# A change to a kernel

A Trainium2 kernel in Tile for eight cores. Each change is traced through the code before it is run; then its result is given, and at the end why.

## The inputs

From the reference program:

~~~python
D_MODEL = 2048
BATCH = 1
SEQ = 256
DEPTH = 1
MIX_WIDTH = D_MODEL
POOL_WIDTH = MIX_WIDTH // 2
RWKV_WIDTH = MIX_WIDTH - POOL_WIDTH
POOL_WINDOWS = (2, 4, 8, 16)
N_POOL_GROUPS = len(POOL_WINDOWS)
POOL_GROUP = POOL_WIDTH // N_POOL_GROUPS
HEAD_SIZE = 64
N_RWKV_HEADS = RWKV_WIDTH // HEAD_SIZE
D_DECAY_LORA = 64
D_AAA_LORA = 64
D_MV_LORA = 32
D_GATE_LORA = 160
D_FF = 4 * D_MODEL
D_PLE = 256
NORM_EPS = 1e-6
GN_EPS = 64e-5
SHIFT_WIDTH = 3 * RWKV_WIDTH + D_DECAY_LORA + D_AAA_LORA + D_GATE_LORA
IN_WIDTH = POOL_WIDTH + SHIFT_WIDTH
kernel_name = "hymba_pool_rwkv7_hybrid"
_drawn_inputs = setup_float32
def setup_float32(seed: int = 0) -> dict:
    key = jax.random.key(0)
    ks = iter(jax.random.split(key, 40))
    f32 = jnp.float32
    def nrm(shape, scale):
        return jax.random.normal(next(ks), shape, f32) * scale
    def unif(shape, lo, hi):
        return jax.random.uniform(next(ks), shape, f32, minval=lo, maxval=hi)
    L, Lm1, D, R = DEPTH, DEPTH - 1, D_MODEL, RWKV_WIDTH
    return {
        "x": nrm((BATCH, SEQ, D), 1.0),
        "p": nrm((DEPTH, BATCH, SEQ, D_PLE), 1.0),
        "attn_norm": 1.0 + nrm((L, D), 0.02),
        "w_in": nrm((L, D, IN_WIDTH), D ** -0.5),
        "mu_shift": unif((L, SHIFT_WIDTH), 0.0, 1.0),
        "w_vres_dn": nrm((Lm1, D, D_MV_LORA), D ** -0.5),
        "mu_vres": unif((Lm1, D_MV_LORA), 0.0, 1.0),
        "v0": nrm((Lm1, R), 0.5),
        "v_up": nrm((Lm1, D_MV_LORA, R), D_MV_LORA ** -0.5),
        "pool_w": nrm((L, N_POOL_GROUPS, POOL_GROUP, POOL_GROUP), POOL_GROUP ** -0.5),
        "pool_scale": 0.5 + nrm((L, POOL_WIDTH), 0.1),
        "w0": unif((L, R), -4.0, 1.0),
        "w_up": nrm((L, D_DECAY_LORA, R), D_DECAY_LORA ** -0.5),
        "a0": nrm((L, R), 0.3),
        "a_up": nrm((L, D_AAA_LORA, R), D_AAA_LORA ** -0.5),
        "g_up": nrm((L, D_GATE_LORA, R), D_GATE_LORA ** -0.5),
        "k_k": 0.85 + nrm((L, R), 0.05),
        "k_a": 1.0 + nrm((L, R), 0.05),
        "r_k": nrm((L, N_RWKV_HEADS, HEAD_SIZE), 0.1),
        "gn_g": 1.0 + nrm((L, R), 0.02),
        "gn_b": nrm((L, R), 0.02),
        "w_out": nrm((L, MIX_WIDTH, D), MIX_WIDTH ** -0.5),
        "mlp_norm": 1.0 + nrm((L, D), 0.02),
        "w_ffn_up": nrm((L, D, D_FF), D ** -0.5),
        "w_ffn_down": nrm((L, D_FF, D), D_FF ** -0.5),
        "ple_norm": 1.0 + nrm((L, D), 0.02),
        "w_ple_gate": nrm((L, D, D), D ** -0.5),
        "w_ple_proj": nrm((L, D_PLE, D), D_PLE ** -0.5),
        "final_norm": 1.0 + nrm((D,), 0.02),
    }
def setup_float32(seed=0):
    import zlib
    import numpy as np
    out = dict(_drawn_inputs(seed))
    spreads = {}
    factors = {'attn_norm': 3.654,
     'k_k': 47.686,
     'k_a': 2.773,
     'gn_g': 155.484,
     'gn_b': 165.842,
     'mlp_norm': 10.407,
     'ple_norm': 200.0,
     'final_norm': 20.332,
     'p': 8.0,
     'pool_scale': 6.216,
     'w_ple_gate': 8.0,
     'w_ple_proj': 8.0}
    for name, (base, spread) in spreads.items():
        noise = np.random.default_rng([zlib.crc32(name.encode()), seed]).standard_normal(out[name].shape)
        drawn = base * np.exp(spread * noise) if base else spread * noise
        out[name] = __import__('jax').numpy.asarray(drawn.astype(out[name].dtype))
    for name, factor in factors.items():
        out[name] = (out[name] * factor).astype(out[name].dtype)
    return out
def setup_inputs():
    return {k: jnp.asarray(v).astype(jnp.bfloat16) for k, v in setup_float32(0).items()}
~~~

## The kernel

This version passes the check below. Parts that the changes do not touch are left out, as marked.

~~~python
import math
import ml_dtypes
import numpy as np
import concourse.bass as bass
from concourse import mybir
ALL = ("core_a", "core_b", "hbm")
AF = mybir.ActivationFunctionType
OP = mybir.AluOpType
BF = mybir.dt.bfloat16
F32 = mybir.dt.float32
def input_shard_spec():
    spec = {
# ... lines 13 to 26 left out
def _masks():
    t = np.arange(64)
    row, col = t[:, None], t[None, :]
# ... lines 30 to 43 left out
def _const_pack():
    ms = _masks()
    ident = np.eye(128, dtype=np.float32)
# ... lines 47 to 67 left out
def kernel(tc, ins, outs):
# ... lines 69 to 71 left out
    with tc.sbuf_pool(name="sb", bufs=1) as sb, tc.psum_pool(name="pp", bufs=1) as pp:
        cnt = [0]
        def T(shape, dt=BF, name=None, tag=None):
            cnt[0] += 1
            if name is None and tuple(shape)[1:] == (256,) and dt == F32:
                return sb.tile(shape, dt, name=f"t{cnt[0]}", tag="tf", bufs=7)
            if name is None and tuple(shape) == (128, 4, 64) and dt == BF:
                return sb.tile(shape, dt, name=f"t{cnt[0]}", tag="m4", bufs=16)
            if name is None and tuple(shape) == (128, 4, 128) and dt == F32:
                return sb.tile(shape, dt, name=f"t{cnt[0]}", tag="rl", bufs=2)
            if tag is not None:
                return sb.tile(shape, dt, name=name, tag=tag, bufs=1)
            return sb.tile(shape, dt, name=name or f"t{cnt[0]}")
        def PS(dt=F32):
            cnt[0] += 1
            t = pp.tile([128, 512], F32, name=f"ps{cnt[0]}", tag="ps", bufs=7)
            return t[:] if dt == F32 else t[:].bitcast(BF)
        V, A, PE = nc.vector, nc.scalar, nc.tensor
        lall = T([36, 8, 256], name="lall")
        poolall = T([128, 8, 256], name="poolall")
        rwall = [T([128, 8, 128], name=f"rwall{h}") for h in range(2)]
        finall = [T([128, 8, 257], name=f"finall{h}") for h in range(2)]
        x1all = [f[:, :, 0:256] for f in finall]
        sq1all = T([8, 256], F32, name="sq1all")
        xT = T([128, 16, 256], name="xT")
        xTv = xT[:].rearrange("p (h j r) t -> p h j (r t)", h=2, j=2)
        dall = [[xTv[:, h, j].rearrange("p (r t) -> p r t", r=8) for j in range(2)] for h in range(2)]
        x2w = T([128, 2, 16, 128], name="x2w")
        x2all = [[x2w[:, h, 8 * j:8 * j + 8, :] for j in range(2)] for h in range(2)]
        rall = T([128, 8, 1], F32, name="rall")
        sq2all = [T([128, 8, 1], F32, name=f"sq2all{h}") for h in range(2)]
        shared = [rall, lall, poolall, *rwall, *finall, sq1all, xT, x2w, *sq2all]
        with tc.collective(replica_groups=G8, shared_outs=[s[:] for s in shared], sems=20) as cc, tc.manual_schedule():
            semi = [0]
            def send(dst, src, pat="R p f -> S p R f", kind="repeat"):
                i = semi[0]
                semi[0] += 1
                inc = cc.remote_dma_broadcast_einops(dst, src, remote_sem=cc.sems[i], **{kind: pat})
                cc.wait_inc(cc.sems[i], inc, acquire=[dst])
# ... lines 111 to 113 left out
            GP = nc.gpsimd
            xs = T([128, 4, 2, 512], name="xs", tag="xs")
# ... lines 116 to 123 left out
            svA, svB, svC = (T([32, 128], name=f"sv{i}") for i in range(3))
            for t in (svA, svB, svC):
                GP.memset(t[:], 0.0)
            lw = T([36, 10, 128], name="lw")
# ... lines 128 to 167 left out
            wo = T([128, 16, 256], name="wo", tag="wo2")
# ... lines 169 to 185 left out
            ident = cst[:, 0:128]
# ... lines 187 to 190 left out
            ones = cst[:, 418:546]
            mk = {n: cst[:, 546 + 64 * i:610 + 64 * i] for i, n in enumerate(_MN)}
            def mb(n, k=2):
                return mk[n].unsqueeze(1).to_broadcast([128, k, 64])
# ... lines 195 to 197 left out
            def keepwarm(n):
                for _ in range(n):
                    PE.matmul(wps[:], lhsT=zer[:], rhs=zer[:].unsqueeze(1).to_broadcast([128, 4, 128]), start=True, stop=True)
# ... lines 201 to 208 left out
            halfs = T([128, 1], name="halfs")
            V.memset(halfs[:], 0.5)
            zcs = {}
# ... lines 212 to 214 left out
            def rsq(out, ssq, scale, eps, n, k=1):
                m = T([n, k], F32)
                V.tensor_scalar(m[:], ssq, scale, eps, OP.mult, OP.add)
                GP.tensor_tensor(out, m[:], nhalf[0:n, 0:k], OP.pow)
# ... lines 219 to 230 left out
            def zl_mm(q):
                for kt in range(4 * q, 4 * q + 4):
                    PE.matmul(zl_p[0:36, 0:256], lhsT=wl[:, kt, :], rhs=xT[:, kt, :], start=kt == 0, stop=kt == 15)
            rown = T([128, 1], F32, name="rown")
            for q in range(4):
                tp = PS(BF).rearrange("p (k t) -> p k t", k=4)
                for k in range(4):
                    for a in range(2):
                        PE.transpose(tp[:, k, a * 128:(a + 1) * 128], xs[:, q, a, k * 128:(k + 1) * 128], ident)
                if q == 1:
                    so_p = PS()
                    PE.matmul(so_p[:, 0:1], lhsT=blkf[:], rhs=sso[:], start=True, stop=True)
                    rsq(rown[:], so_p[:, 0:1], 1.0 / 2048, 1e-6, 128)
                    send(rall[:], rown[:])
                for k in range(4):
                    kt = q * 4 + k
                    if k < (4, 2, 2, 2)[q]:
                        V.tensor_scalar(xT[:, kt, :], tp[:, k, :], an[:, kt:kt + 1], None, OP.mult)
                    else:
                        A.activation(xT[:, kt, :], tp[:, k, :], AF.Copy, scale=an[:, kt:kt + 1])
                if q == 3:
                    V.tensor_copy(identf[:], ident)
# ... lines 253 to 263 stand in the diff
                return scs[id(sv)][0:p, o + j:o + j + 1]
            zl_s = T([36, 256], F32, name="zl_s")
            A.activation(zl_s[:], zl_p[0:36, 0:256], AF.Copy)
            rhs = T([128, 8, 32], F32, name="rhs")
            V.tensor_tensor(rhs[:], rall[:].to_broadcast([128, 8, 32]), tm.unsqueeze(1).to_broadcast([128, 8, 32]), OP.mult)
            keepwarm(1)
            rb_p = PS()
            PE.matmul(rb_p[:, 0:256], lhsT=onesf[:], rhs=rhs[:].rearrange("p r t -> p (r t)"), start=True, stop=True)
# ... lines 272 to 277 stand in the diff
            def shift(nm, zp, n, mucol, outs_, deng, rbv=None):
                zc = zcs[nm]
                V.tensor_tensor(zc[:, 1:257], zp[0:n, 0:256], rb[0:n, :] if rbv is None else rbv, OP.mult)
                df = T([n, 256], F32)
                deng.tensor_tensor(df[:], zc[:, 0:256], zc[:, 1:257], OP.subtract)
                for o in outs_:
                    V.scalar_tensor_tensor(o, df[:], mucol, zc[:, 1:257], OP.mult, OP.add)
            zl = T([36, 256], F32, name="zl")
            shift("l", zl_s, 36, col("mul", 0, 36), [zl[:]], V, rb_p[0:36, 0:256])
            tl = T([36, 256], F32)
            A.activation(tl[:], zl[:], AF.Tanh, scale=lco[:, 3:4])
# ... lines 289 to 291 left out
            V.scalar_tensor_tensor(ls[:], tl[:], lco[:, 2:3], al[:], OP.mult, OP.add)
            send(lall[:], ls[:])
# ... lines 294 to 309 left out
            pw = T([128, 2, 128], name="pw")
            SY.dma_start(out=pw[:], in_=ins["pool_w"][0, 0].rearrange("(k p) d -> p k d", p=128))
            pm_d = nc.inline_tensor(_pool_mats(), name="pm_d")
            pm = T([128, 2, 256], name="pm", tag="pm")
# ... lines 314 to 318 left out
            xo = T([128, 2, 256], name="xo", tag="xo")
            SY.dma_start(out=xo[:], in_=x[0, :, bass.ds(psy * 256, 256)].rearrange("(a p) c -> p a c", p=128))
            wod(2)
            wod(3)
            wj = T([128, 2, 256], name="wj")
            SY.dma_start(out=wj[:], in_=ins["w_ple_proj"][0].rearrange("(k p) c -> p k c", p=128))
            pt = T([128, 2, 256], name="pt")
            SY.dma_start(out=pt[:], in_=ins["p"][0, 0].rearrange("(a p) c -> p a c", p=128))
# ... lines 327 to 333 left out
            k_p = PS()
            zmm(ws["k"], 128, k_p)
            k_ = T([128, 256], F32, name="k_")
            shift("k", k_p, 128, col("muk"), [k_[:]], V)
            kks = T([128, 256], name="kks", tag="kks")
            A.activation(kks[:], k_[:], AF.Square, scale=col("kk"))
            kk0 = T([128, 256], F32)
# ... lines 341 to 347 stand in the diff
            ua_p = PS()
            lora([(0, 0), (1, 1)], ua_p, 0)
            lora([(2, 1), (3, 2), (4, 3)], ua_p, 256)
# ... lines 351 to 373 stand in the diff
            HS = (slice(0, 64), slice(64, 128))
            e5 = -0.5 * math.exp(-0.5)
            def F128(dt=F32):
                cnt[0] += 1
                return sb.tile([128, 128], dt, name=f"f{cnt[0]}", tag="f128", bufs=8)
            def M2(n=2, name=None, dt=BF):
# ... lines 380 to 383 left out
            def c2(ap):
                return ap.rearrange("p (c s) -> p c s", c=2)
            def PS3(n):
                return PS()[:, 0:64 * n].rearrange("p (c s) -> p c s", c=n)
            def mm4(out, lhsT, rhs, extra=()):
                for c in range(2):
                    for h in HS:
                        prs = [(lhsT, rhs), *extra]
                        for n, (l, r) in enumerate(prs):
                            PE.matmul(out(c)[h], lhsT=l(c)[h], rhs=r(c)[h], start=n == 0, stop=n == len(prs) - 1)
# ... lines 394 to 396 left out
            vz = []
# ... lines 398 to 404 left out
            zpt, dT = zdt[:, 0], zdt[:, 1]
# ... lines 406 to 417 left out
            def fill(n):
                for _ in range(n):
                    if nfill[0] < len(fillers):
                        fillers[nfill[0]]()
                        nfill[0] += 1
            wk = T([128, 8, 256], F32, name="wk", tag="xs")
            L, Ep, En, Ea, ta, km, r_, v_ = (wk[:, i, :] for i in range(8))
            at, rt, bt, kt_ = ([M2(2, f"{n}{h}") for h in range(2)] for n in ("at", "rt", "bt", "kt"))
            rtf, ktf, MrkT = ([M2(2, f"{n}{h}", F32) for h in range(2)] for n in ("rtf", "ktf", "MrkT"))
            A1, A1T, O32, O32T, O64, IM, IMT = ([None, None] for _ in range(7))
            MakT, MrbT, pa_, X, Z = ([None, None] for _ in range(5))
            Fs = T([128, 3], F32, name="Fs")
            F = T([128, 3], F32, name="F")
            L3 = L.rearrange("p (c s) -> p c s", c=4)
            tws = [F128(), F128()]
            for h in range(2):
                A.activation(tws[h][:], ua_p[:, 128 * h:128 * h + 128], AF.Tanh, bias=hw0[:], scale=0.5)
            for h in range(2):
                A.activation(ta[:, H2[h]], ua_p[:, 256 + 128 * h:384 + 128 * h], AF.Tanh, bias=ha0[:], scale=0.5)
            Lcs, lds = [F128(), F128()], [F128(), F128()]
            def ldecay(h):
# ... lines 439 to 496 stand in the diff
                A.activation(km1[:], ta[:, sl], AF.Identity, scale=hka[:], bias=omka[:])
                GP.tensor_tensor(km[:, sl], km1[:], k_[:, sl], OP.mult)
                GP.tensor_tensor(ktf[h][:], c2(km[:, sl]), c2(En[:, sl]), OP.mult)
                GP.tensor_copy(kt_[h][:], ktf[h][:])
                A.activation(Ep[:, sl], Lcs[h][:], AF.Exp)
            i64 = lambda c: mk["i64"]
            def pair(lx, rx, lz, rz, ex=None, ez=None, nf=0):
# ... lines 504 to 507 left out
                mm4(ch(pz), ch(lz), ch(rz), extra=[(i64, ch(ez))] if ez is not None else ())
                A.activation(Zo[:], pz, AF.Copy)
                fill(nf)
                return Xo, Zo
# ... lines 512 to 533 stand in the diff
            for h in range(2):
                pK = PS3(2)
                mm4(ch(pK), ch(kt_[h]), ch(at[h]))
                MakT[h] = M2()
# ... lines 538 to 553 stand in the diff
                tk_p = PS(BF)[:, 0:384].rearrange("p (m c s) -> p m c s", m=3, c=2)
                for m, src in enumerate((bt[h], kt_[h], at[h])):
                    for c in range(2):
                        for hh in HS:
                            PE.transpose(tk_p[hh, m, c, :], src[hh, c, :], ident[hh, hh])
                A.activation(vbk[h][:, 0:2], tk_p[:, 0:2], AF.Copy)
                A.activation(WA[h][:, :, 1, :], tk_p[:, 2], AF.Copy)
            T2, T1 = [None, None], [None, None]
            for h in range(2):
                T2[h], T1[h] = pair(O32T[h], X[h], O32[h], Z[h], nf=2)
            for h in range(2):
                vt_p = PS3(2)
                vh = c2(v_[:, H2[h]])
                for c in range(2):
                    for hh in HS:
                        PE.transpose(vt_p[hh, c, :], vh[hh, c, :], identf[hh, hh])
                V.tensor_copy(vtf[h][:], vt_p)
                A.activation(vbk[h][:, 2], vt_p, AF.Copy)
            Bt = [lambda c, h=h: vbk[h][:, 0, c, :] for h in range(2)]
            Kt = [lambda c, h=h: vbk[h][:, 1, c, :] for h in range(2)]
            Vt = [lambda c, h=h: vbk[h][:, 2, c, :] for h in range(2)]
            for h in range(2):
                X[h], Z[h] = pair(Z[h], T2[h], X[h], T1[h], X[h], Z[h], nf=1)
            for h in range(2):
# ... lines 578 to 583 stand in the diff
            T64, Z64 = [None, None], [None, None]
            for h in range(2):
                pT1 = PS3(2)
                mm4(ch(pT1), ch(O64[h]), ch(Z[h]))
# ... lines 588 to 593 stand in the diff
                mm4(lambda c: pR[:, 2 + c, :], ch(ktf[h]), ch(rtf[h]))
                MrbT[h] = M2()
                V.tensor_tensor(MrbT[h][:], pR[:, 0:2, :], mb("ui"), OP.mult)
                V.tensor_tensor(MrkT[h][:], pR[:, 2:4, :], mb("ui"), OP.mult)
            for h in range(2):
                pZ = PS3(2)
                mm4(ch(pZ), ch(X[h]), ch(T64[h]), extra=[(i64, ch(Z[h]))])
# ... lines 601 to 606 stand in the diff
            for h in range(2):
                pU = PS()[:, 0:256].rearrange("p (c x s) -> p c x s", c=2, x=2)
                mm4(lambda c: pU[:, c, :, :], ch(Z64[h]), lambda c: WA[h][:, c, :, :])
                Uv[h], Ua[h] = M2(), M2()
                V.tensor_copy(Ua[h][:], pU[:, :, 1, :])
                A.activation(Uv[h][:], pU[:, :, 0, :], AF.Copy)
                fill(2)
            for h in range(2):
# ... lines 615 to 618 left out
                V.tensor_tensor(PT[h][:], pP[:, 0:2, :], mb("i64"), OP.add)
                V.tensor_tensor(RT[h][:], pP[:, 2:4, :], rtf[h][:], OP.add)
                fill(1)
            mixs = [T([128, 128], name=f"mix{h}") for h in range(2)]
            mv = T([128, 4, 2], F32, name="mv")
# ... lines 624 to 630 stand in the diff
                s_p = PS()
                for hh in HS:
                    prs = [(Bt[h](i), Uv[h][:, i, :]), (Kt[h](i), Vt[h](i))] + ([(PT[h][:, i, :], S[:])] if S is not None else [])
# ... lines 634 to 640 stand in the diff
                S = Ss[c]
                y_p = PS()
                for hh in HS:
                    prs = [(MrkT[h][:, i, :], vtf[h][:, i, :]), (MrbT[h][:, i, :], Uv[h][:, i, :])] + ([(RT[h][:, i, :], S[:])] if S is not None else [])
                    for n, (l, r) in enumerate(prs):
                        PE.matmul(y_p[hh, 0:64], lhsT=l[hh], rhs=r[hh], start=n == 0, stop=n == len(prs) - 1)
                V.bn_stats(st[:, c, :], y_p[:, 0:64])
                V.bn_aggr(mv[:, c, :], st[:, c, :])
                ys.append(y_p)
            yns, rss = [None] * 2, [None] * 2
            def gn_rs(hf):
                rss[hf] = T([128, 2], F32, name=f"rs{hf}")
                rsq(rss[hf][:], mv[:, 2 * hf:2 * hf + 2, 1], 1.0, 64e-5, 128, 2)
            def mixout(hf):
# ... lines 655 to 657 left out
                yt_p = PS()
                for i in range(2):
                    V.tensor_scalar(yn[:, i, :], ys[c + i][:, 0:64], mv[:, c + i, 0:1], rs[:, i:i + 1], OP.subtract, OP.mult)
                    for hh in HS:
                        PE.transpose(yt_p[hh, i * 64:(i + 1) * 64], yn[hh, i, :], identf[hh, hh])
                my = F128()
# ... lines 664 to 704 stand in the diff
            for hf in range(2):
                tsl = slice(hf * 128, hf * 128 + 128)
                ops = []
                for j in range(2):
                    o_p = PS()
                    ops.append(o_p)
                    for R in range(8):
                        PE.matmul(o_p[:, 0:128], lhsT=wo[:, 8 + R, j * 128:(j + 1) * 128], rhs=rwall[hf][:, R, :], start=R == 0, stop=R == 7)
                    V.scalar_tensor_tensor(x1g[hf][:, j, :], o_p[:, 0:128], col("mn", j), xom[:, j, tsl], OP.mult, OP.add)
                send(x1all[hf], x1g[hf][:].rearrange("p j t -> p (j t)"))
                for j in range(2):
                    V.tensor_tensor(x1[:, j, tsl], ops[j][:, 0:128], xoT[:, j, tsl], OP.add)
                A.activation(sq1[:, :, tsl], x1[:, :, tsl], AF.Square)
            wd = T([128, 8, 2048], name="wd")
            GP.tensor_copy(wd[0:1, 0:1, 0:1], x1g[1][0:1, 1:2, 0:1])
            for cb in range(8):
                SY.dma_start(out=wd[:, :, cb * 256:cb * 256 + 256],
                             in_=ins["w_ffn_down"][0, :, cb * 256:cb * 256 + 256].rearrange("(k p) c -> p k c", p=128))
            wg = T([128, 16, 256], name="wg", tag="wp")
            for hf in range(4):
                SY.dma_start(out=wg[:, hf * 4:hf * 4 + 4, :], in_=ins["w_ple_gate"][0, hf * 512:(hf + 1) * 512, :].rearrange("(k p) c -> p k c", p=128))
            def ssq1_a():
                s1_p = PS()
                for j in range(2):
                    PE.matmul(s1_p[0:1, 0:256], lhsT=ones[:, 0:1], rhs=sq1[:, j, :], start=j == 0, stop=j == 1)
                s1 = T([1, 256], F32)
                A.activation(s1[:], s1_p[0:1, 0:256], AF.Copy)
                send(sq1all[:], s1[:], "R p f -> S (R p) f")
            r2b = T([128, 256], F32, name="r2b")
            def ssq1_b():
                s1b_p = PS()
# ... lines 736 to 741 stand in the diff
            hfs = []
            for hf in range(2):
                hT = hTw[:, hf]
                for f4 in range(2):
                    u_p = PS().rearrange("p (f t) -> p f t", f=4)
                    for f in range(4):
                        ft = f4 * 4 + f
                        for kt in range(16):
                            PE.matmul(u_p[:, f, :], lhsT=wu[:, kt, ft * 128:(ft + 1) * 128],
                                      rhs=x1all[hf][:, kt // 2, (kt % 2) * 128:(kt % 2) * 128 + 128], start=kt == 0, stop=kt == 15)
                    rl = T([128, 4, 128], F32)
                    A.activation(rl[:], u_p, AF.Relu)
                    V.tensor_tensor(hT[:, f4 * 4:f4 * 4 + 4, :], rl[:], rl[:], OP.mult)
                hfs.append(hT)
# ... lines 756 to 841 stand in the diff
~~~

## The check

Each version is built for the chip and then run in the instruction-level simulator with its race detector on. The run must end, and the outputs must be finite and agree with the reference within bounds. A version can fail by a data race, a semaphore race, a deadlock, NaN or inf, wrong values, a read of memory that it has not written, or a refusal by the build. The simulator fills memory that was never written with NaN and refuses most reads of bytes that still belong to an earlier tile. Tile gives a tile its slot at its first write; tiles of one tag take their slots in the order in which the code first writes them, while other ready work may be reordered; a deadlock over slots is found when the kernel is built.

## Change 1, to the kernel above

~~~diff
--- before.py
+++ after.py
@@ -253,11 +253,14 @@
             for q in range(4):
                 zl_mm(q)
             scs = {}
-            def unpack(sv, name):
+            def unpack(sv, name, act=False):
                 sv_p = PS(BF)
                 PE.transpose(sv_p[:, 0:32], sv[:], ident[0:32, 0:32])
                 sc = T([128, 32], F32, name=name)
-                V.tensor_copy(sc[:], sv_p[:, 0:32])
+                if act:
+                    A.activation(sc[:], sv_p[:, 0:32], AF.Copy)
+                else:
+                    V.tensor_copy(sc[:], sv_p[:, 0:32])
                 scs[id(sv)] = sc
             def col(n, j=0, p=128):
                 sv, o = rows[n]
@@ -272,6 +275,12 @@
             unpack(svA, "scA")
             rb = T([128, 256], F32, name="rb")
             A.activation(rb[:], rb_p[:, 0:256], AF.Copy)
+            unpack(svB, "scB", True)
+            hw0, ha0, hka, omka = (T([128, 1], F32) for _ in range(4))
+            GP.tensor_scalar(hw0[:], col("w0"), 0.5, None, OP.mult)
+            GP.tensor_scalar(ha0[:], col("a0"), 0.5, None, OP.mult)
+            GP.tensor_scalar(hka[:], col("ka"), 0.5, None, OP.mult)
+            GP.tensor_scalar(omka[:], col("ka"), -0.5, 1.0, OP.mult, OP.add)
             def zmm(wt, n, zp, kts=range(16)):
                 for kt in kts:
                     PE.matmul(zp[0:n, 0:256], lhsT=wt[:, kt, :], rhs=xT[:, kt, :], start=kt == 0, stop=kt == 15)
@@ -341,7 +350,8 @@
             V.tensor_scalar(kk0[:], k_[:], col("kk"), None, OP.mult)
             r_p = PS()
             zmm(ws["r"], 128, r_p)
-            unpack(svB, "scB")
+            zr = zcs["r"]
+            V.tensor_tensor(zr[:, 1:257], r_p[:, 0:256], rb[:], OP.mult)
             def lora(pairs, p, o):
                 for n, (i, r) in enumerate(pairs):
                     PE.matmul(p[:, o:o + 256], lhsT=lw[:, i, :], rhs=lall[:, r, :], start=n == 0, stop=n == len(pairs) - 1)
@@ -351,23 +361,10 @@
             kn_p = PS()
             for a in range(2):
                 PE.matmul(kn_p[:, 2 * a:2 * a + 2], lhsT=kks[:, a * 128:(a + 1) * 128], rhs=hsel, start=True, stop=True)
-            g_p = PS()
-            lora([(5, 3), (6, 4), (7, 5), (8, 6), (9, 7)], g_p, 0)
-            gb_p = PS()
-            for i in range(5, 10):
-                PE.matmul(gb_p[:, 0:1], lhsT=lw[:, i, :], rhs=halfs[0:36, :], start=i == 5, stop=i == 9)
-            keepwarm(2)
-            hw0, ha0, hka, omka = (T([128, 1], F32) for _ in range(4))
-            V.tensor_scalar(hw0[:], col("w0"), 0.5, None, OP.mult)
-            V.tensor_scalar(ha0[:], col("a0"), 0.5, None, OP.mult)
-            V.tensor_scalar(hka[:], col("ka"), 0.5, None, OP.mult)
-            V.tensor_scalar(omka[:], col("ka"), -0.5, 1.0, OP.mult, OP.add)
             knm = T([128, 4], F32, name="knm")
             V.tensor_scalar(knm[:], kn_p[:, 0:4], 1e-24, None, OP.max)
             rnt = T([128, 4], F32, name="rnt")
             GP.tensor_tensor(rnt[:], knm[:], nhalf[:], OP.pow)
-            zr = zcs["r"]
-            V.tensor_tensor(zr[:, 1:257], r_p[:, 0:256], rb[:], OP.mult)
             rdf = T([128, 256], F32)
             GP.tensor_tensor(rdf[:], zr[:, 0:256], zr[:, 1:257], OP.subtract)
             H2 = [slice(0, 128), slice(128, 256)]
@@ -439,58 +436,72 @@
                 sl = H2[h]
                 V.tensor_scalar(lds[h][:], tws[h][:], e5, e5, OP.mult, OP.add)
                 V.tensor_tensor_scan(L[:, sl], rmask[:, sl], lds[h][:], 0.0, OP.mult, OP.add)
-            def lexp(h):
-                sl = H2[h]
+            def lcen(h):
                 Lh = L3[:, 2 * h:2 * h + 2, :]
-                Lc, La = Lcs[h], F128()
-                V.scalar_tensor_tensor(c2(Lc[:]), Lh[:, :, 63:64].to_broadcast([128, 2, 64]), -0.5, Lh, OP.mult, OP.add)
-                A.activation(En[:, sl], Lc[:], AF.Exp, scale=-1.0)
-                V.tensor_tensor(La[:], Lc[:], lds[h][:], OP.subtract)
-                A.activation(Ea[:, sl], La[:], AF.Exp)
-            def lab(h):
-                sl = H2[h]
-                akk = F128()
-                V.scalar_tensor_tensor(akk[:], ta[:, sl], 1.0, kkn[:, sl], OP.add, OP.mult)
-                V.scalar_tensor_tensor(bt[h][:], c2(akk[:]), 0.5, c2(En[:, sl]), OP.mult, OP.mult)
-                V.scalar_tensor_tensor(at[h][:], c2(kkn[:, sl]), -1.0, c2(Ea[:, sl]), OP.mult, OP.mult)
+                V.scalar_tensor_tensor(c2(Lcs[h][:]), Lh[:, :, 63:64].to_broadcast([128, 2, 64]), -0.5, Lh, OP.mult, OP.add)
+                A.activation(En[:, H2[h]], Lcs[h][:], AF.Exp, scale=-1.0)
+            def lprev(h):
+                La = F128()
+                V.tensor_tensor(La[:], Lcs[h][:], lds[h][:], OP.subtract)
+                A.activation(Ea[:, H2[h]], La[:], AF.Exp)
             def mab_mm(h):
                 pA = PS3(4)
                 pa_[h] = pA
                 mm4(lambda c: pA[:, c, :], ch(at[h]), ch(bt[h]))
                 mm4(lambda c: pA[:, 2 + c, :], ch(bt[h]), ch(at[h]))
+            pas = [T([128, 4, 64], name=f"pas{h}") for h in range(2)]
             def mab_mask(h):
                 pA = pa_[h]
                 A1[h], A1T[h] = M2(), M2()
                 V.tensor_tensor(A1[h][:], pA[:, 0:2, :], mb("l16"), OP.mult)
                 V.tensor_tensor(A1T[h][:], pA[:, 2:4, :], mb("u16"), OP.mult)
+                A.activation(pas[h][:], pA, AF.Copy)
                 IM[h], IMT[h] = M2(), M2()
                 GP.tensor_tensor(IM[h][:], A1[h][:], mb("i64"), OP.add)
                 GP.tensor_tensor(IMT[h][:], A1T[h][:], mb("i64"), OP.add)
             ldecay(0)
-            lexp(0)
+            lcen(0)
+            ldecay(1)
+            lprev(0)
             rnx = T([128, 4, 64], name="rnx")
             V.tensor_copy(rnx[:], rnt[:].unsqueeze(2).to_broadcast([128, 4, 64]))
             rnx2 = rnx[:].rearrange("p x j -> p (x j)")
+            lcen(1)
+            lprev(1)
+            fill(8)
             rn_p = PS()
             for a in range(2):
                 PE.matmul(rn_p[:, a * 128:(a + 1) * 128], lhsT=rnx2[:, a * 128:(a + 1) * 128], rhs=ident, start=True, stop=True)
+            g_p = PS()
+            lora([(5, 3), (6, 4), (7, 5), (8, 6), (9, 7)], g_p, 0)
+            for i in range(5, 10):
+                PE.matmul(g_p[:, 256:257], lhsT=lw[:, i, :], rhs=halfs[0:36, :], start=i == 5, stop=i == 9)
             kkn = T([128, 256], F32, name="kkn")
-            for h in range(2):
+            akks = [F128(), F128()]
+            def lab_a(h):
                 V.tensor_tensor(kkn[:, H2[h]], kk0[:, H2[h]], rn_p[:, H2[h]], OP.mult)
-                if h == 0:
-                    lab(0)
-            fill(8)
+                V.scalar_tensor_tensor(akks[h][:], ta[:, H2[h]], 1.0, kkn[:, H2[h]], OP.add, OP.mult)
+            def lab_b(h):
+                V.scalar_tensor_tensor(bt[h][:], c2(akks[h][:]), 0.5, c2(En[:, H2[h]]), OP.mult, OP.mult)
+                V.scalar_tensor_tensor(at[h][:], c2(kkn[:, H2[h]]), -1.0, c2(Ea[:, H2[h]]), OP.mult, OP.mult)
+            lab_a(0)
+            lab_b(0)
+            fill(4)
             mab_mm(0)
-            ldecay(1)
+            fill(4)
+            lab_a(1)
             mab_mask(0)
-            lexp(1)
-            lab(1)
-            fill(4)
+            lab_b(1)
             mab_mm(1)
+            keepwarm(2)
+            mab_mask(1)
             for a in range(2):
                 V.scalar_tensor_tensor(warm[:, 0:128], identf[:], 1.0, rb[:, a * 128:(a + 1) * 128], OP.mult, OP.mult, accum_out=rstd[:, a:a + 1])
             V.scalar_tensor_tensor(r_, rdf[:], col("mur"), zr[:, 1:257], OP.mult, OP.add)
-            mab_mask(1)
+            unpack(svC, "scC", True)
+            gbias = T([128, 1], F32, name="gbias")
+            gs = T([128, 256], F32, name="gs")
+            G1 = T([128, 256], F32, name="G1")
             for h in range(2):
                 sl = H2[h]
                 km1 = F128()
@@ -512,22 +523,28 @@
             B2, B2T, B4, B4T, B8, B8T, P1, P1T, P2, P2T = ([None, None] for _ in range(10))
             for h in range(2):
                 B2[h], B2T[h] = pair(A1T[h], A1[h], A1[h], A1T[h], nf=2)
+            A.activation(gbias[:], g_p[:, 256:257], AF.Copy)
+            A.activation(gs[:], g_p[:, 0:256], AF.Identity, bias=gbias[:])
+            A.activation(G1[:], gs[:], AF.Copy, scale=col("gg"))
             for h in range(2):
                 O32[h], O32T[h] = M2(), M2()
-                V.tensor_tensor(O32[h][:], pa_[h][:, 0:2, :], mb("l32"), OP.mult)
-                V.tensor_tensor(O32T[h][:], pa_[h][:, 2:4, :], mb("u32"), OP.mult)
+                GP.tensor_tensor(O32[h][:], pas[h][:, 0:2, :], mb("l32"), OP.mult)
+                GP.tensor_tensor(O32T[h][:], pas[h][:, 2:4, :], mb("u32"), OP.mult)
+            shift("v", vz[0], 128, col("muv"), [v_], V)
             for h in range(2):
                 B4[h], B4T[h] = pair(B2T[h], B2[h], B2[h], B2T[h], nf=2)
                 P1[h], P1T[h] = pair(IMT[h], B2[h], IM[h], B2T[h], IM[h], IMT[h], nf=2)
             for h in range(2):
                 O64[h] = M2()
-                V.tensor_tensor(O64[h][:], pa_[h][:, 0:2, :], mb("l64"), OP.mult)
+                GP.tensor_tensor(O64[h][:], pas[h][:, 0:2, :], mb("l64"), OP.mult)
             for h in range(2):
                 V.tensor_tensor(rtf[h][:], c2(r_[:, H2[h]]), c2(Ep[:, H2[h]]), OP.mult)
                 GP.tensor_copy(rt[h][:], rtf[h][:])
             for h in range(2):
                 B8[h], B8T[h] = pair(B4T[h], B4[h], B4[h], B4T[h], nf=2)
                 P2[h], P2T[h] = pair(P1T[h], B4[h], P1[h], B4T[h], P1[h], P1T[h], nf=2)
+            br = T([128, 256], name="br", tag="kks")
+            V.scalar_tensor_tensor(br[:], r_, col("rk"), km, OP.mult, OP.mult)
             vbk = [T([128, 3, 2, 64], name=f"vbk{h}") for h in range(2)]
             vtf = [T([128, 2, 64], F32, name=f"vtf{h}") for h in range(2)]
             WA = [T([128, 2, 2, 64], name=f"WA{h}") for h in range(2)]
@@ -538,16 +555,6 @@
                 V.tensor_tensor(MakT[h][:], pK, mb("us"), OP.mult)
             for h in range(2):
                 X[h], Z[h] = pair(P2T[h], B8[h], P2[h], B8T[h], P2[h], P2T[h], nf=2)
-            shift("v", vz[0], 128, col("muv"), [v_], V)
-            unpack(svC, "scC")
-            gbias = T([128, 1], F32, name="gbias")
-            V.tensor_copy(gbias[:], gb_p[:, 0:1])
-            gs = T([128, 256], F32, name="gs")
-            A.activation(gs[:], g_p[:, 0:256], AF.Identity, bias=gbias[:])
-            G1 = T([128, 256], F32, name="G1")
-            A.activation(G1[:], gs[:], AF.Copy, scale=col("gg"))
-            br = T([128, 256], name="br", tag="kks")
-            V.scalar_tensor_tensor(br[:], r_, col("rk"), km, OP.mult, OP.mult)
             bo_p = PS()
             PE.matmul(bo_p[:, 0:256], lhsT=bones, rhs=br[:], start=True, stop=True)
             for h in range(2):
@@ -578,6 +585,12 @@
                 pW = PS3(2)
                 mm4(ch(pW), ch(MakT[h]), Vt[h])
                 A.activation(WA[h][:, :, 0, :], pW, AF.Copy)
+            fill(100)
+            for m in range(2):
+                d_p = PS()
+                for a in range(2):
+                    PE.matmul(d_p[:, 0:256], lhsT=zpt[:, a, m * 128:(m + 1) * 128], rhs=pm[:, a, :], start=a == 0, stop=a == 1)
+                A.activation(dT[:, m, :], d_p[:, 0:256], AF.Copy)
             A2 = T([128, 256], F32, name="A2")
             V.tensor_tensor(A2[:], bo_p[:, 0:256], v_, OP.mult)
             V.scalar_tensor_tensor(A2[:], A2[:], col("gb"), gs[:], OP.add, OP.mult)
@@ -588,6 +601,12 @@
                 T64[h] = M2()
                 V.tensor_copy(T64[h][:], pT1)
                 fill(1)
+            po_p = PS()
+            for m in range(2):
+                PE.matmul(po_p[:, 0:256], lhsT=pw[:, m, :], rhs=dT[:, m, :], start=m == 0, stop=m == 1)
+            po = T([128, 256], name="po")
+            A.activation(po[:], po_p[:, 0:256], AF.Copy, scale=col("psc"))
+            send(poolall[:], po[:])
             for h in range(2):
                 pR = PS3(4)
                 mm4(lambda c: pR[:, c, :], ch(bt[h]), ch(rt[h]))
@@ -601,6 +620,12 @@
                 Z64[h] = M2()
                 V.tensor_copy(Z64[h][:], pZ)
                 fill(1)
+            xoT = T([128, 2, 256], F32, name="xoT", tag="xoT")
+            xo_p = PS(BF).rearrange("p (j t) -> p j t", j=4)
+            for j in range(2):
+                for a in range(2):
+                    PE.transpose(xo_p[:, j, a * 128:(a + 1) * 128], xo[:, a, j * 128:(j + 1) * 128], ident)
+            A.activation(xoT[:], xo_p[:, 0:2, :], AF.Copy)
             V.tensor_tensor(Fs[:].unsqueeze(2), L3[:, 0:3, 63:64], L3[:, 1:4, 63:64], OP.add)
             A.activation(F[:], Fs[:], AF.Exp, scale=0.5)
             Uv, Ua, PT, RT = ([None, None] for _ in range(4))
@@ -624,7 +649,6 @@
             st = T([128, 4, 6], F32, name="st")
             Ss = [None]
             ys = []
-            xoT = T([128, 2, 256], F32, name="xoT", tag="xoT")
             def state(c):
                 h, i = c // 2, c % 2
                 S = Ss[-1]
@@ -634,7 +658,7 @@
                     for n, (l, r) in enumerate(prs):
                         PE.matmul(s_p[hh, 0:64], lhsT=l[hh], rhs=r[hh], start=n == 0, stop=n == len(prs) - 1)
                 Sn = T([128, 64], name=f"S{c}")
-                V.tensor_scalar(Sn[:], s_p[:, 0:64], F[:, c:c + 1], None, OP.mult)
+                A.activation(Sn[:], s_p[:, 0:64], AF.Copy, scale=F[:, c:c + 1])
                 Ss.append(Sn)
             def outp(c):
                 h, i = c // 2, c % 2
@@ -664,41 +688,27 @@
                 V.tensor_tensor(my[:], yt_p[:, 0:128], G1[:, H2[hf]], OP.mult)
                 V.tensor_tensor(mixs[hf][:], my[:], A2[:, H2[hf]], OP.add)
                 send(rwall[hf][:], mixs[hf][:])
-            fill(100)
+            xom = T([128, 2, 256], F32, name="xom", tag="pj")
+            def wpool(j):
+                o_p = PS()
+                for R in range(8):
+                    PE.matmul(o_p[:, 0:256], lhsT=wo[:, R, j * 128:(j + 1) * 128], rhs=poolall[:, R, :], start=R == 0, stop=R == 7)
+                V.tensor_tensor(xoT[:, j, :], xoT[:, j, :], o_p[:, 0:256], OP.add)
+                A.activation(xom[:, j, :], xoT[:, j, :], AF.Copy, scale=col("mn", j))
             state(0)
             outp(0)
             state(1)
             outp(1)
             gn_rs(0)
             state(2)
-            for m in range(2):
-                d_p = PS()
-                for a in range(2):
-                    PE.matmul(d_p[:, 0:256], lhsT=zpt[:, a, m * 128:(m + 1) * 128], rhs=pm[:, a, :], start=a == 0, stop=a == 1)
-                A.activation(dT[:, m, :], d_p[:, 0:256], AF.Copy)
+            outp(2)
+            wpool(0)
             mixout(0)
-            outp(2)
             outp(3)
             gn_rs(1)
-            po_p = PS()
-            for m in range(2):
-                PE.matmul(po_p[:, 0:256], lhsT=pw[:, m, :], rhs=dT[:, m, :], start=m == 0, stop=m == 1)
-            po = T([128, 256], name="po")
-            A.activation(po[:], po_p[:, 0:256], AF.Copy, scale=col("psc"))
-            send(poolall[:], po[:])
-            xo_p = PS(BF).rearrange("p (j t) -> p j t", j=4)
-            for j in range(2):
-                for a in range(2):
-                    PE.transpose(xo_p[:, j, a * 128:(a + 1) * 128], xo[:, a, j * 128:(j + 1) * 128], ident)
-            A.activation(xoT[:], xo_p[:, 0:2, :], AF.Copy)
+            wpool(1)
             mixout(1)
-            xom = T([128, 2, 256], F32, name="xom", tag="pj")
-            for j in range(2):
-                o_p = PS()
-                for R in range(8):
-                    PE.matmul(o_p[:, 0:256], lhsT=wo[:, R, j * 128:(j + 1) * 128], rhs=poolall[:, R, :], start=R == 0, stop=R == 7)
-                V.tensor_tensor(xoT[:, j, :], xoT[:, j, :], o_p[:, 0:256], OP.add)
-                V.tensor_scalar(xom[:, j, :], xoT[:, j, :], col("mn", j), None, OP.mult)
+            keepwarm(3)
             x1 = T([128, 2, 256], F32, name="x1")
             sq1 = T([128, 2, 256], name="sq1")
             x1g = [T([128, 2, 128], name=f"x1g{h}") for h in range(2)]
@@ -736,6 +746,24 @@
                 PE.matmul(s1b_p[:, 0:256], lhsT=onesf[0:8, :], rhs=sq1all[:], start=True, stop=True)
                 V.tensor_scalar(r2b[:], s1b_p[:, 0:256], 1.0 / 2048, 1e-6, OP.mult, OP.add)
                 V.reciprocal(r2b[:], r2b[:])
+            pT_p = PS(BF).rearrange("p (j t) -> p j t", j=4)
+            for j in range(2):
+                for a in range(2):
+                    PE.transpose(pT_p[:, j, a * 128:(a + 1) * 128], pt[:, a, j * 128:(j + 1) * 128], ident)
+            pT = T([128, 2, 256], name="pT", tag="pm")
+            A.activation(pT[:], pT_p[:, 0:2, :], AF.Copy)
+            keepwarm(2)
+            pj = T([128, 2, 256], F32, name="pj", tag="pj")
+            for a in range(2):
+                pj_p = PS()
+                for j in range(2):
+                    PE.matmul(pj_p[:, 0:256], lhsT=pT[:, j, a * 128:(a + 1) * 128], rhs=wj[:, j, :], start=j == 0, stop=j == 1)
+                A.activation(pj[:, a, :], pj_p[:, 0:256], AF.Copy, scale=0.5)
+            keepwarm(2)
+            tw = T([128, 8, 256], F32, name="tw", tag="xs")
+            x1pn, x2 = tw[:, 0:2, :], tw[:, 2:4, :]
+            for j in range(2):
+                GP.tensor_scalar(x1pn[:, j, :], x1[:, j, :], col("pn", j), None, OP.mult)
             dsw = T([128, 2, 2, 8, 128], name="dsw", tag="wo2")
             dsend = [[dsw[:, h, j] for j in range(2)] for h in range(2)]
             hTw = T([128, 2, 8, 128], name="hTw", tag="wv")
@@ -756,86 +784,108 @@
                 if hf == 0:
                     ssq1_a()
             ssq1_b()
-            for hf in range(2):
+            def down(hf, j, d0, n):
                 hT = hfs[hf]
-                for j in range(2):
-                    for d4 in range(2):
-                        dn_p = PS().rearrange("p (f t) -> p f t", f=4)
-                        for dd in range(4):
-                            mt = (d4 * 4 + dd) * 2 + j
-                            for ft in range(8):
-                                PE.matmul(dn_p[:, dd, :], lhsT=wd[:, ft, mt * 128:(mt + 1) * 128], rhs=hT[:, ft, :], start=ft == 0, stop=ft == 7)
-                        if d4 == 0:
-                            V.tensor_copy(dsend[hf][j][:, 0:4, :], dn_p)
-                        else:
-                            A.activation(dsend[hf][j][:, 4:8, :], dn_p, AF.Copy)
-                    send(dall[hf][j], dsend[hf][j], "R p S f -> S p R f", "rearrange")
-            pT_p = PS(BF).rearrange("p (j t) -> p j t", j=4)
-            for j in range(2):
-                for a in range(2):
-                    PE.transpose(pT_p[:, j, a * 128:(a + 1) * 128], pt[:, a, j * 128:(j + 1) * 128], ident)
-            pT = T([128, 2, 256], name="pT", tag="pm")
-            A.activation(pT[:], pT_p[:, 0:2, :], AF.Copy)
-            pj = T([128, 2, 256], F32, name="pj", tag="pj")
-            for a in range(2):
-                pj_p = PS()
-                for j in range(2):
-                    PE.matmul(pj_p[:, 0:256], lhsT=pT[:, j, a * 128:(a + 1) * 128], rhs=wj[:, j, :], start=j == 0, stop=j == 1)
-                A.activation(pj[:, a, :], pj_p[:, 0:256], AF.Copy, scale=0.5)
-            x2 = T([128, 2, 256], F32, name="x2", tag="xoT")
-            for hf in range(2):
+                dn_p = PS().rearrange("p (f t) -> p f t", f=4)
+                for dd in range(n):
+                    mt = (d0 + dd) * 2 + j
+                    for ft in range(8):
+                        PE.matmul(dn_p[:, dd, :], lhsT=wd[:, ft, mt * 128:(mt + 1) * 128], rhs=hT[:, ft, :], start=ft == 0, stop=ft == 7)
+                V.tensor_tensor(dsend[hf][j][:, d0:d0 + n, :], dn_p[:, 0:n, :],
+                                r2b[:, hf * 128:hf * 128 + 128].unsqueeze(1).to_broadcast([128, n, 128]), OP.mult)
+            def a2a(hf, j):
+                send(dall[hf][j], dsend[hf][j], "R p S f -> S p R f", "rearrange")
+            sq2 = tw[:, 6, :].bitcast(BF).rearrange("p (h j t) -> p h j t", h=2, j=2)
+            def x2sum(hf, j):
                 tsl = slice(hf * 128, hf * 128 + 128)
-                sq2 = T([128, 2, 128])
-                for j in range(2):
-                    r_p = PS()
-                    for R in range(8):
-                        PE.matmul(r_p[:, 0:128], lhsT=ident, rhs=dall[hf][j][:, R, :], start=R == 0, stop=R == 7)
-                    V.tensor_tensor(x2[:, j, tsl], r_p[:, 0:128], r2b[:, tsl], OP.mult)
-                    V.tensor_tensor(x2[:, j, tsl], x2[:, j, tsl], x1[:, j, tsl], OP.add)
-                    x2g = T([128, 128])
-                    V.tensor_scalar(x2g[:], x2[:, j, tsl], col("pn", j), None, OP.mult)
-                    send(x2all[hf][j], x2g[:])
-                    A.activation(sq2[:, j, :], x2[:, j, tsl], AF.Square)
+                r_p = PS()
+                for R in range(8):
+                    PE.matmul(r_p[:, 0:128], lhsT=ident, rhs=dall[hf][j][:, R, :], start=R == 0, stop=R == 7)
+                x2g = T([128, 128])
+                V.scalar_tensor_tensor(x2g[:], r_p[:, 0:128], col("pn", j), x1pn[:, j, tsl], OP.mult, OP.add)
+                send(x2all[hf][j], x2g[:])
+                V.tensor_tensor(x2[:, j, tsl], r_p[:, 0:128], x1[:, j, tsl], OP.add)
+                A.activation(sq2[:, hf, j, :], x2[:, j, tsl], AF.Square)
+            xts = [None, None]
+            pjx = tw[:, 4:6, :]
+            def s2mm(hf):
+                tsl = slice(hf * 128, hf * 128 + 128)
                 s2_p = PS()
                 for j in range(2):
-                    PE.matmul(s2_p[:, 0:1], lhsT=sq2[:, j, :], rhs=ones[:, 0:1], start=j == 0, stop=j == 1)
+                    PE.matmul(s2_p[:, 0:1], lhsT=sq2[:, hf, j, :], rhs=ones[:, 0:1], start=j == 0, stop=j == 1)
                 s2 = T([128, 1], F32)
                 V.tensor_copy(s2[:], s2_p[:, 0:1])
                 send(sq2all[hf][:], s2[:])
-            fins = []
-            for hf in range(2):
-                tsl = slice(hf * 128, hf * 128 + 128)
                 xt_p = PS()
                 for j in range(2):
                     PE.matmul(xt_p[:, j * 128:(j + 1) * 128], lhsT=x2[:, j, tsl], rhs=identf[:], is_transpose=True, start=True, stop=True)
+                V.tensor_tensor(pjx[:, hf, :], xt_p[:, 0:256], pj[:, hf, :], OP.add)
+            hr2 = [None, None]
+            gts = [None, None]
+            def gate_r(hf):
                 s2s = T([128, 1], F32)
                 V.tensor_reduce(s2s[:], sq2all[hf][:].rearrange("p r f -> p (r f)"), mybir.AxisListType.X, OP.add)
-                r2 = T([128, 1], F32)
-                rsq(r2[:], s2s[:], 1.0 / 2048, 1e-6, 128)
-                hr2 = T([128, 1], F32)
-                V.tensor_scalar(hr2[:], r2[:], 0.5, None, OP.mult)
-                gt_p = PS()
-                for j in range(2):
-                    for R in range(8):
-                        PE.matmul(gt_p[:, 0:256], lhsT=x2all[hf][j][:, R, :], rhs=wg[:, 2 * R + j, :], start=j == 0 and R == 0, stop=j == 1 and R == 7)
-                tg = T([128, 256], F32)
-                A.activation(tg[:], gt_p[:, 0:256], AF.Tanh, scale=hr2[:])
+                hr2[hf] = T([128, 1], F32, name=f"hr2{hf}")
+                rsq(hr2[hf][:], s2s[:], 4.0 / 2048, 4e-6, 128)
+            def gate_mm(hf, j):
+                if j == 0:
+                    gts[hf] = PS()
+                for R in range(8):
+                    PE.matmul(gts[hf][:, 0:256], lhsT=x2all[hf][j][:, R, :], rhs=wg[:, 2 * R + j, :], start=j == 0 and R == 0, stop=j == 1 and R == 7)
+            tgs = [None, None]
+            def gate_t(hf):
+                tgs[hf] = T([128, 256], F32)
+                A.activation(tgs[hf][:], gts[hf][:, 0:256], AF.Tanh, scale=hr2[hf][:])
+            def final_x(hf):
                 x3 = T([128, 256], F32)
-                V.scalar_tensor_tensor(x3[:], tg[:], 1.0, pj[:, hf, :], OP.add, OP.mult)
-                V.tensor_tensor(x3[:], x3[:], xt_p[:, 0:256], OP.add)
+                V.tensor_tensor(x3[:], tgs[hf][:], pj[:, hf, :], OP.mult)
+                V.tensor_tensor(x3[:], x3[:], pjx[:, hf, :], OP.add)
                 fin = T([128, 257], name=f"fin{hf}")
                 jk = T([128, 256])
                 s3p = T([128, 1], F32)
                 A.activation(jk[:], x3[:], AF.Square, accum_out=s3p[:])
-                V.tensor_copy(fin[:, 256:257], s3p[:])
+                A.activation(fin[:, 256:257], s3p[:], AF.Copy)
                 V.tensor_tensor(fin[:, 0:256], x3[:], fnb[:], OP.mult)
                 send(finall[hf][:], fin[:])
             obw = T([128, 2, 8, 256], name="obw", tag="wo2")
-            for hf in range(2):
+            def final_o(hf):
                 s3 = T([128, 1], F32)
                 V.tensor_reduce(s3[:], finall[hf][:, :, 256:257].rearrange("p r f -> p (r f)"), mybir.AxisListType.X, OP.add)
                 r3 = T([128, 1], F32)
                 rsq(r3[:], s3[:], 1.0 / 2048, 1e-6, 128)
                 ob = obw[:, hf]
-                V.tensor_scalar(ob, finall[hf][:, :, 0:256], r3[:], None, OP.mult)
-                nc.sync.dma_start(out=outs[0][0, hf * 128:(hf + 1) * 128, :], in_=ob.rearrange("p r f -> p (r f)"))
+                for q, eng in ((0, nc.sync), (1, nc.scalar)):
+                    V.tensor_scalar(ob[:, 4 * q:4 * q + 4], finall[hf][:, 4 * q:4 * q + 4, 0:256], r3[:], None, OP.mult)
+                    eng.dma_start(out=outs[0][0, hf * 128:(hf + 1) * 128, q * 1024:q * 1024 + 1024], in_=ob[:, 4 * q:4 * q + 4].rearrange("p r f -> p (r f)"))
+            down(0, 0, 0, 4)
+            down(0, 0, 4, 4)
+            a2a(0, 0)
+            down(0, 1, 0, 4)
+            down(0, 1, 4, 4)
+            a2a(0, 1)
+            down(1, 0, 0, 4)
+            x2sum(0, 0)
+            down(1, 0, 4, 4)
+            a2a(1, 0)
+            x2sum(0, 1)
+            down(1, 1, 0, 4)
+            s2mm(0)
+            down(1, 1, 4, 2)
+            down(1, 1, 6, 2)
+            a2a(1, 1)
+            gate_r(0)
+            gate_mm(0, 0)
+            gate_mm(0, 1)
+            gate_t(0)
+            x2sum(1, 0)
+            x2sum(1, 1)
+            s2mm(1)
+            final_x(0)
+            gate_mm(1, 0)
+            gate_r(1)
+            keepwarm(2)
+            gate_mm(1, 1)
+            gate_t(1)
+            final_x(1)
+            final_o(0)
+            final_o(1)
~~~

### Trace

1. The diff, hunk by hunk.
- `unpack` gains `act`, which makes ScalarE evacuate `sv_p`.
- `unpack(svB)` and `hw0, ha0, hka, omka` move up; the four constants go to `GP`.
- The `zr` multiply moves next to `r_p`; `g_p`/`gb_p` leave this place.
- `lexp`/`lab` split into `lcen`, `lprev`, `lab_a`, `lab_b` (tag `f128`, 8 slots). `g_p` now holds columns 0:256 and 256:257. New `pas` tiles, [128,4,64] bf16.
- `unpack(svC)`, `gbias`, `gs`, `G1`, `shift("v")`, `br` move up; O32, O32T and O64 are made on `GP` from `pas`.
- `d_p`, `po_p`, `send(poolall)`, `xoT` move between the solver stages; `Sn` goes to ScalarE.
- `wpool(j)` replaces the pooled output block; `xom` on tag `pj`.
- `pT`, `pj` move before the FFN; `tw` on tag `xs` holds x1pn, x2, pjx, sq2.
- The tail becomes `down`, `a2a`, `x2sum`, `s2mm`, `gate_*`, `final_*`, interleaved; output DMAs come from two queues.

2. Early scB. `hw0` reads `col("w0")`, so scB must exist: `unpack(svB, "scB", True)` stands directly above. Its source has `GP.memset(t[:], 0.0)`, followed by loads in omitted lines. Were the loads coded before this transpose? Their place is left out. If they were coded later, the transpose would take zeros. Nothing printed shows that. The SBUF operands `sc` and the [128,1] outputs are legal for GpSimd, which only lacks PSUM. ScalarE may read the bf16 data in `sv_p`.

3. `f128` slots, by first write: tws0, tws1, lds0, Lc0, lds1, La0, Lc1, La1 make 8. akk0 is ninth. tws0 was last read by `V.tensor_scalar(lds[h][:], tws[h][:]...)` in `ldecay(0)`, which is earlier, so a slot is free. akk1 follows tws1, read in `ldecay(1)`. km1 for h=0 can use lds0, last read in `lprev(0)`. km1 for h=1 comes after `A.activation(Ep[:, sl], Lcs[h][:], AF.Exp)` of h=0, which frees Lc0. Even strict rotation has no cycle here.

4. Decay data. `lcen(1)` reads L3 chunks 2:4, written by `ldecay(1)` just before. `lprev(1)` reads Lcs[1] and lds[1], both written. `lab_b(0)` reads En, Ea and kkn of half 0; `lab_a(0)` writes kkn half 0 from `rn_p`. `lab_a(1)` precedes `lab_b(1)` and `mab_mm(1)`. The formulas for at and bt are unchanged.

5. `g_p` bank. The first group, five matmuls over 0:256, ends before the second starts at column 256. The second's `start=i == 5` clears the whole bank's written-bits. The Trainium skill's PSUM page says only bits are cleared, not data. No later matmul adds to 0:256, so g is intact, and 257 columns fit 512. The first read of 256:257 is `gbias`, after all ten matmuls.

6. `pas`. All four blocks are copied from `pA` in `mab_mask`, written by `mab_mm`: 0:2 hold at·bt and 2:4 the transpose. O32 reads 0:2, O32T reads 2:4, O64 reads 0:2. GpSimd now touches SBUF only. Previously the masks multiplied fp32; a 0/1 mask after bf16 rounding yields the same bf16 value as rounding after it. VectorE and ScalarE both read the `pA` bank: does that collide? These are tile reads of one tensor, and the tile layer serialises same-bank pairs of engines.

7. `shift("v", vz[0], ...)` moves earlier. Fillers run before it: 8+4+4=16 and then two pairs with nf=2, so 20. Formerly 12+4+8+8+4=36 ran. Does the v projection finish within 20? The filler list is left out. A projection has 16 k-tiles, so one k-tile per filler with v first would complete exactly at 16. If pool came first, `vz[0]` would be missing or partial. This cannot be settled from the printed lines. The split 8+4+4 agrees with v first but does not prove it.

8. PSUM tags, 7 slots. After `fill(8)`: v's tile, rn_p, g_p, pA0 = 4. rn_p ends with `lab_a(1)`. At the B2 pairs: v, g_p, perhaps a pool projection tile, and two to four solver tiles; pA0 and pA1 have been released by the `pas` copies, read by ScalarE before the pairs. That is at most 7, and each pair's evacuations come before the next pair's first write, so 5 suffice. After `gs` and `shift("v")` two more leave. Formerly pa_ of both halves, g_p and gb_p stayed live across the pairs, so pressure falls.

9. The `bo_p` stretch: bo_p is live until A2; beside it are perhaps a pool projection tile, and tk_p, pair outputs, vt_p and pW, each of these four evacuated in its own iteration. The state stretch: y0, s, y1, s, y2, then o_p and yt_p give at most y0, y1, y2, o_p, yt_p = 5. `mixout(0)` releases y0 and y1 before y3. No cycle.

10. Pool path. d_p reads `zpt` after `fill(100)`, which drains the list. `po_p` reads both dT blocks, written by the loop m=0,1. `wpool` adds o_p into xoT, written before `Fs`. xom[:, 0] and xom[:, 1] are both written before the x1g loop reads them. po_p and `pw` match in shape [128,2,128].

11. ScalarE `Sn`: `scale=F[:, c:c+1]`, c=0,1,2 against F of width 3. F is written before `Uv`. In bounds.

12. Reused tags. pT takes `pm` after the d_p matmuls. pj takes `pj` after the x1g reads of xom. br takes `kks` after the kn_p matmuls. tw takes `xs` (8192 bytes, the size of wk) after v_, r_, L3 and En were last read. dsw takes `wo2` after the last `wo` matmul, and obw follows the `a2a` sends. All last readers stand earlier in the code.

13. tw layout: rows 0:2 x1pn, 2:4 x2, 4:6 pjx, row 6 sq2. Row 6 has 256 fp32 = 512 bf16 = 2·2·128. No overlap; row 7 is never read. x1pn reads x1 after both halves were written.

14. Down projection. dall values now carry r2b, written by `ssq1_b()` before the first `down`. r2b[:, hf·128:+128] is per token and equal on every core, so scaling before the sum equals scaling after it up to bf16. Blocks: (0,4),(4,4) for three pairs; for (1,1) 0:4, 4:6, 6:8 cover eight. x2g = r·pn + x1·pn = pn·x2.

15. Gate and final. hr2 = (4·ms+4e-6)^-0.5 = half the old r2. x3 = tg·pj + (xt+pj), as before. gate_mm(hf,0) has start at R=0 and gate_mm(hf,1) stops; interleaved keepwarm writes another tile, `wps`. s2mm(1) precedes gate_r(1). Every x2all part is sent before its gate_mm.

16. Sends: rall, lall, poolall, 2 rwall, 2 x1all, sq1all, 4 dall, 4 x2all, 2 sq2all, 2 finall = 20, equal to `sems=20`; each index has one sender and one wait. Order: could a core wait for message i before its peers can send it? All cores run the same order and each wait follows its own send, whose inputs are earlier messages. Order of receive: dall[0][0] is sent before x2sum(0,0).

17. Remote overwrites. dall overlays xT. A peer sends dall only after r2b, hence after all cores' sq1 and x1, which rest on rwall from every core and thus on k, r, v; pool z is behind poolall. finall overlays x1all, whose readers are the up matmuls, before any dall send; fin needs x2all and so every dall. Ordered. The output halves on the two queues are disjoint, 0:1024 and 1024:2048.

18. Weighing. No printed line gives a fault. The riskiest access is `shift("v", vz[0], ...)` after 20 fillers in place of 36, with early svB second; both rest on omitted lines. The riskiest printed one, remote dall writes over xT, is closed by the multiply with `r2b`, which needs every core's sq1. A pass is expected.

Verdict before the run: it passes the check (chance of passing: 77 in 100).

### Result

The version passed the check.

## Why change 1 passed

A near version produced NaN or inf:

~~~text
concourse.bass_interp.WorkerFailure: Worker process crashed during simulation: 1 (exit code 1), 4 (exit code 1), 5 (exit code 1)
Worker 1 raised bass_rust.NonfiniteError: fin0_2025 has 1 nan elements, 0.0030281007751937986%
(The other workers' errors are in this exception's `raised`, and on stderr.)
~~~

From that version to this one:

~~~diff
--- before.py
+++ after.py
@@ -91,5 +91,5 @@
         poolall = T([128, 8, 256], name="poolall")
         rwall = [T([128, 8, 128], name=f"rwall{h}") for h in range(2)]
-        finall = [T([128, 8, 258], name=f"finall{h}") for h in range(2)]
+        finall = [T([128, 8, 257], name=f"finall{h}") for h in range(2)]
         x1all = [f[:, :, 0:256] for f in finall]
         sq1all = T([8, 256], F32, name="sq1all")
@@ -841,7 +841,9 @@
                 V.tensor_tensor(x3[:], tgs[hf][:], pj[:, hf, :], OP.mult)
                 V.tensor_tensor(x3[:], x3[:], pjx[:, hf, :], OP.add)
-                fin = T([128, 258], name=f"fin{hf}")
+                fin = T([128, 257], name=f"fin{hf}")
                 jk = T([128, 256])
-                A.activation(jk[:], x3[:], AF.Square, accum_out=fin[:, 256:258].bitcast(F32))
+                s3p = T([128, 1], F32)
+                A.activation(jk[:], x3[:], AF.Square, accum_out=s3p[:])
+                A.activation(fin[:, 256:257], s3p[:], AF.Copy)
                 V.tensor_tensor(fin[:, 0:256], x3[:], fnb[:], OP.mult)
                 send(finall[hf][:], fin[:])
@@ -849,5 +851,5 @@
             def final_o(hf):
                 s3 = T([128, 1], F32)
-                V.tensor_reduce(s3[:], finall[hf][:, :, 256:258].bitcast(F32).rearrange("p r f -> p (r f)"), mybir.AxisListType.X, OP.add)
+                V.tensor_reduce(s3[:], finall[hf][:, :, 256:257].rearrange("p r f -> p (r f)"), mybir.AxisListType.X, OP.add)
                 r3 = T([128, 1], F32)
                 rsq(r3[:], s3[:], 1.0 / 2048, 1e-6, 128)
~~~

The riskiest spot is the sum of squares that travels inside the bf16 tile `fin`. In the passing code the fp32 sum goes to `s3p`, and `A.activation(fin[:, 256:257], s3p[:], AF.Copy)` converts it to bf16. All 257 columns are then real bf16 values, and the receiver reduces `finall[hf][:, :, 256:257]` as bf16.

The near version wrote the sum's raw fp32 bytes with `accum_out=fin[:, 256:258].bitcast(F32)`. Seen as bf16, those four bytes are two elements. The high half of a finite fp32 is a finite bf16. The low half is only mantissa bits, and they can spell an all-ones exponent, which can be a NaN.

The message fits: `fin0_2025 has 1 nan elements`, and 1 of 128·258 = 33024 elements is 0.0030281 %. The message gives no column, but the count points to a low half: a NaN in `x3` would spoil both its own column and the high half of that row's sum, so more than one element. That the finite check reads the tile under its declared bf16 dtype comes from the message, not from a skill page. The price of the fix is one bf16 rounding of each core's partial sum, and the passing run shows the check allows it.

Elsewhere, early remote writes of `dall` over `xT` are held back by data: the sender's `hT` needs `x1all` from every core, and the multiply by `r2b` also needs every core's `sq1`.

On a chip. No chip run of this version is shown, and a pass in the simulator leaves that open.

The trace in hindsight. The forecast was right. Steps 16 and 17 carried it: 20 sends against `sems=20`, and the data chain before the remote overwrites of xT and x1all. Three details are wrong, though none changes the verdict. Step 10 gives `po_p` the shape [128,2,128]; it is a [128,512] PSUM tile, and only `pw` has that shape. Step 16 says each index has one sender; one `send` call uses each index, but all eight cores push to it, and `cc.wait_inc` by default holds no engine itself, while this core's later accesses to the acquired buffer wait. Step 17 says `fin` needs every `dall`; by data `fin` of half 0 needs only the `dall` parts of half 0, which is enough, since `finall[0]` overlays only `x1all[0]`. The trace is also incomplete: step 15 compared the gate and `x3` but never looked at how `s3p` enters `fin`, the place where the near version broke, although this change moved that copy from VectorE to ScalarE. Steps 2 and 7 rested on left-out lines. The result settles both for the simulator: scB held usable values at its earlier transpose, and `vz[0]` was complete after 20 fillers in place of 36. The guess of one k-tile per filler with v first remains unshown.

To carry over. When a change packs an fp32 statistic into a bf16 message tile, check whether it is converted or bitcast: under this finite check, the low half of raw fp32 bytes can read as a bf16 NaN.
